# A change to a kernel

A Trainium2 kernel in raw Bass. Each change is traced through the code before it is run; then its result is given, and at the end why.

## The inputs

From the reference program:

~~~python
D_MODEL = 2048
BATCH = 1
SEQ = 512
DEPTH = 1
DEC_BATCH = 1
DEC_SEQ = 32
PAST_LEN = 512
CHUNK = 64
MIX_WIDTH = D_MODEL
A_DK = 64
A_DV = 2 * A_DK
A_HEADS = (MIX_WIDTH // 2) // A_DV
B_DH = 64
B_HEADS = (MIX_WIDTH // 2) // B_DH
B_KV_HEADS = B_HEADS // 4
B_GROUP = B_HEADS // B_KV_HEADS
WINDOW = 128
WINDOW_CHUNKS = WINDOW // CHUNK
D_FF = ((11 * D_MODEL // 4) + 127) // 128 * 128
CONV_W = 3
Q_BLOCK = 128
EPS = 1e-6
NEG = -1e30
A_QW = A_HEADS * 2 * A_DK
A_KW = A_HEADS * 2 * A_DK
A_VW = A_HEADS * A_DV
B_QW = B_HEADS * B_DH
B_KW = B_KV_HEADS * B_DH
B_VW = B_KV_HEADS * B_DH
IN_WIDTH = A_QW + A_KW + A_VW + B_QW + B_KW + B_VW
IN_SPLITS = [A_QW, A_QW + A_KW, A_QW + A_KW + A_VW, A_QW + A_KW + A_VW + B_QW,
             A_QW + A_KW + A_VW + B_QW + B_KW]
kernel_name = 'hybrid_diffattn_sinkswa_convffn_stream'
~~~

The reference program's inputs, by name, type and shape:

~~~text
x_prompt: float32 [1, 512, 2048]
x_sample: float32 [1, 32, 2048]
cache_a_k: float32 [1, 1, 512, 8, 128]
cache_a_v: float32 [1, 1, 512, 8, 128]
cache_b_k: float32 [1, 1, 128, 4, 64]
cache_b_v: float32 [1, 1, 128, 4, 64]
state_conv: float32 [1, 1, 2, 11264]
c_prompt: float32 [1, 2048]
c_sample: float32 [1, 2048]
w_mod: float32 [1, 2048, 12288]
b_mod: float32 [1, 12288]
g_attn: float32 [1, 2048]
w_in: float32 [1, 2048, 4608]
lambda_q1: float32 [1, 64]
lambda_k1: float32 [1, 64]
lambda_q2: float32 [1, 64]
lambda_k2: float32 [1, 64]
subln_g: float32 [1, 128]
sinks: float32 [1, 16]
w_out: float32 [1, 2048, 2048]
g_ffn: float32 [1, 2048]
w_up: float32 [1, 2048, 11264]
conv_w: float32 [1, 3, 11264]
conv_b: float32 [1, 11264]
w_down: float32 [1, 5632, 2048]
g_final: float32 [2048]
~~~

## The kernel

This version passes the check below. Parts that the changes do not touch are left out, as marked.

~~~python
from contextlib import ExitStack
import concourse.bass as bass
from concourse import mybir
F32 = mybir.dt.float32
F32R = mybir.dt.float32r
ALU = mybir.AluOpType
ACT = mybir.ActivationFunctionType
AX = mybir.AxisListType
P = 128
D = 2048
KT = D // P
TP, TS = 512, 32
T = TP + TS
QT = TP // P
# ... lines 15 to 17 left out
BLK = 8
CW = BLK * P
NR = 4
NW = 4
PAST = 512
CHUNK = 64
A_HEADS, A_DK, A_DV = 8, 64, 128
# ... lines 25 to 27 left out
DFF = 5632
FT = DFF // P
GRP = 4
NG = FT // GRP
EPS = 1e-6
LAMBDA_INIT = 0.2
NEG_LARGE = -2.0 ** 110
LOWEST = -3.0e38
ZSLABS = 36
ZH = 2 * ZSLABS
OH = 2 * KT
MOD_FIRST = 4
# ... lines 40 to 46 stand in the diff
def slope_b(h):
    return 2.0 ** (-8.0 * (h + 1) / B_HEADS)
SLABS = [(x, h) for h in range(A_HEADS) for x in "qkv"]
# ... lines 50 to 52 left out
SLAB_OF = {x: s for s, x in enumerate(SLABS)}
# ... lines 54 to 65 left out
    for u, first in ((0, 54), (1, 56), (2, 58), (4, 66), (5, 68), (6, 70)):
# ... lines 67 to 99 left out
def pv_blocks(t):
# ... lines 101 to 109 left out
    first = (P, 0, 0, [(129 * e, P, "new", 0, 64 * e, 64, 64 * e, P * e) for e in range(2)])
# ... lines 111 to 116 left out
for _k, (_hf, _p, _n, _t, _x) in enumerate(SLOTS):
    if _k and SLOTS[_k - 1][3] is not None and has_out(SLOTS[_k - 1][3]):
        BANK6.append(("p", SLOTS[_k - 1][3]))
    if _x:
        BANK6.append(("x",) + _x)
USE6 = {x: n + 1 for n, x in enumerate(BANK6)}
OUTS = [t for t in range(len(TURNS)) if has_out(t)]
OUT_COUNT = {t: n + 1 for n, t in enumerate(OUTS)}
OUT_A = {t: n + 1 for n, t in enumerate([t for t in OUTS if is_a(t)])}
OUT_B = {t: n + 1 for n, t in enumerate([t for t in OUTS if not is_a(t)])}
# ... lines 127 to 133 stand in the diff
    if _hf + 2 < ZH + OH:
        STREAM.append(("w", _hf + 2))
RAW_OF = {x: r for r, x in enumerate(STREAM)}
# ... lines 137 to 141 left out
LOADED = {}
_count = [0] * NR
for _r, _x in enumerate(STREAM):
    _count[_r % NR] += 16 * (chunk_dmas(_x[1]) if _x[0] == "w" else 1)
# ... lines 146 to 152 stand in the diff
F_BANKS = (0, 6, 4)
def build(nc, A, O):
    w_in, w_out, w_mod = A["w_in"][0], A["w_out"][0], A["w_mod"][0]
    w_up, w_down = A["w_up"][0], A["w_down"][0]
    scratch = nc.dram_tensor("x_transposed", (KT, P, T), F32, kind="Internal").ap()
    ctx = ExitStack()
    with ctx:
        def on(stack, name, shape, dt=F32):
            return stack.enter_context(nc.sbuf_tensor(name, shape, dt))
# ... lines 162 to 170 stand in the diff
        mod = on(ctx, "mod", [P, MOD_TILES, 2])
        cs = on(ctx, "cs", [P, KT, 2])
        ident = on(ctx, "ident", [P, P])
        ones = on(ctx, "ones", [P, P])
        tiny = on(ctx, "tiny", [P, 16])
        sinks = on(ctx, "sinks", [P, B_HEADS])
        stats = on(ctx, "stats", [P, 4, 20])
# ... lines 178 to 184 stand in the diff
        x_hi = on(ctx, "x_hi", [P, KT, T], F32R)
# ... lines 186 to 193 stand in the diff
        zq = [on(st1, f"zq{i}", [P, T]) for i in range(2)]
        zk = [on(st1, f"zk{i}", [P, T]) for i in range(2)]
        zv = on(st1, "zv", [P, T])
# ... lines 197 to 210 left out
        gsub = on(st1, "gsub", [P, P])
# ... lines 212 to 224 left out
        st3.close()
        ps = ctx.enter_context(nc.psum_tensor("ps", [P, 8, 512], F32))
        psw = ps[:, :, :].rearrange("p b n -> p (b n)")
        def bank(b, n=1):
            return psw[:, 512 * b:512 * (b + n)]
        G = [bank(0), bank(1)]
# ... lines 231 to 237 stand in the diff
        sq_ok, ss_ok, sd_ok, rs_ok = sem("sq_ok"), sem("ss_ok"), sem("sd_ok"), sem("rs_ok")
        m_used, m_late, mod_ok = sem("m_used"), sem("m_late"), sem("mod_ok")
        n_mul, n_aff, n_hi, x_ok = sem("n_mul"), sem("n_aff"), sem("n_hi"), sem("x_ok")
        act_own, dve_own, pool_own = sem("act_own"), sem("dve_own"), sem("pool_own")
        s_hi, s_lo = sem("s_hi"), sem("s_lo")
        g_done, g_free = sem("g_done"), sem("g_free")
        lam_dot, lam_exp, small_ok = sem("lam_dot"), sem("lam_exp"), sem("small_ok")
        tab_ok = sem("tab_ok")
        t_score, t_ttr, t_exp, t_comb = sem("t_score"), sem("t_ttr"), sem("t_exp"), sem("t_comb")
        b6_done, b6_free = sem("b6_done"), sem("b6_free")
        t_pv, t_o, t_rstd, t_on_a, t_on_b = sem("t_pv"), sem("t_o"), sem("t_rstd"), sem("t_on_a"), sem("t_on_b")
        t_ot, t_otev = sem("t_ot"), sem("t_otev")
        st_k, st_v, ld_pk, ld_pv = sem("st_k"), sem("st_v"), sem("ld_pk"), sem("ld_pv")
        xr = [sem(f"xr{i}") for i in range(4)]
        u_done, u_ev, c_gate, c_val, c_silu, y_mul, y_hi_ok, y_ok = (
            sem(x) for x in ("u_done", "u_ev", "c_gate", "c_val", "c_silu", "y_mul", "y_hi_ok", "y_ok"))
        d_done, d_ev = sem("d_done"), sem("d_ev")
        f_mul, f_t, f_eva, f_evd, store = sem("f_mul"), sem("f_t"), sem("f_eva"), sem("f_evd"), sem("store")
        uc_t, uc_ev = sem("uc_t"), sem("uc_ev")
        ld_sub, st_win, st_conv = sem("ld_sub"), sem("st_win"), sem("st_conv")
        ext_ok, cv_ok = sem("ext_ok"), sem("cv_ok")
        block = ctx.enter_context(nc.Block())
        def w_in_cols(s):
# ... lines 261 to 264 left out
            if x == "q":
                head = 2 * B_GROUP * m + (i - A_HEADS) % 4
                return [(base + B_DH * head, B_DH), (base + B_DH * (head + B_GROUP), B_DH)]
# ... lines 268 to 295 stand in the diff
                elif x[1] < ZH:
                    s, half = x[1] // 2, x[1] % 2
                    at = 0
                    for c0, n in w_in_cols(s):
                        src = w_in[1024 * half:1024 * half + 1024, c0:c0 + n]
                        sp.dma_start(dst[:, :, at:at + n], src.rearrange("(k p) n -> p k n", p=P)
                                     ).then_inc(ld_raw[slot], 16)
                        at += n
                else:
                    n, half = (x[1] - ZH) // 2, x[1] % 2
                    if half == 0:
                        sp.dma_start(dst, w_out[0:1024, P * n:P * n + P].rearrange("(k p) n -> p k n", p=P)
                                     ).then_inc(ld_raw[slot], 16)
                    else:
                        for u in range(2):
                            for m in range(2):
                                r0 = 1024 + 512 * m + 256 * u
                                src = w_out[r0:r0 + 256, P * n:P * n + P]
                                sp.dma_start(dst[64 * u:64 * u + 64, 4 * m:4 * m + 4, :],
                                             src.rearrange("(i p) n -> p i n", p=64)
                                             ).then_inc(ld_raw[slot], 16)
            def up(c, nth, j, k, base):
                slot = c % NR
                sp.wait_ge(s_lo, nth - NR + 1)
                sp.dma_start(w_raw[slot][:, :].rearrange("p (k n) -> p k n", n=P),
                             w_up[1024 * k:1024 * k + 1024, bass.ds(base + P * j, P)]
                             .rearrange("(k p) n -> p k n", p=P)).then_inc(ld_raw[slot], 16)
            def down(c, nth, g, n0_):
                slot = c % NR
                sp.wait_ge(s_lo, nth - NR + 1)
                sp.dma_start(w_raw[slot][:, :].rearrange("p (k n) -> p k n", n=256),
                             w_down[bass.ds(g * (GRP * P), GRP * P), P * n0_:P * n0_ + 256]
# ... lines 328 to 342 stand in the diff
                sp.dma_start(O["y_p"][0, :, 512 * q:512 * q + 512].rearrange("(t p) n -> p t n", p=P),
                             y_nat[:, 0:QT, 512 * q:512 * q + 512]).then_inc(store, 16)
                sp.dma_start(O["y_s"][0, :, 512 * q:512 * q + 512],
                             y_nat[0:TS, QT, 512 * q:512 * q + 512]).then_inc(store, 16)
            sp.wait_ge(store, 16 * 8)
        @block.gpsimd
        def _(pool):
            own = [0]
            def step(ins):
                own[0] += 1
                ins.then_inc(pool_own, 1)
                pool.wait_ge(pool_own, own[0])
            pool.memset(ones[:, :], 1.0).then_inc(consts, 1)
            step(pool.memset(ident[:, :], 0.0))
            pool.affine_select(out=ident[:, :], in_=ident[:, :], compare_op=ALU.not_equal, fill=1.0, base=0,
# ... lines 358 to 363 stand in the diff
                if item == "p":
                    return
                if item == "s":
                    lo = 0 if ki < A_HEADS else P - TS
                    for x, b, sm in (("v", v_nat[ki % 2], st_v), ("k", k_nat, st_k)):
                        if ki < A_HEADS:
                            dst = O[f"a{x}_s"][0, 0, :, ki, :]
                        else:
                            m = ki - A_HEADS
                            dst = O[f"b{x}_s"][0, 0, lo:, 2 * m:2 * m + 2, :].rearrange("t h d -> t (h d)")
                        pool.dma_start(dst, b[0:TS, 4 * P:5 * P]).then_inc(sm, 16)
                elif ki < A_HEADS:
                    dst = O[f"a{item}_p"][0, 0, :, ki, :].rearrange("(t p) d -> p t d", p=P)
                    pool.dma_start(dst, buf[:, 0:512].rearrange("p (t d) -> p t d", d=P)).then_inc(sem_, 16)
                else:
                    m = ki - A_HEADS
                    dst = O[f"b{item}_p"][0, 0, :, 2 * m:2 * m + 2, :].rearrange("t h d -> t (h d)")
# ... lines 381 to 452 left out
            for r in range(4):
                dst = O["conv_p" if r < 2 else "conv_s"][0, 0, r % 2, :].rearrange("(j p) -> j p", p=P)
                pool.dma_start(dst, u_rows[0:2 * FT, r, :]).then_inc(st_conv, 16)
# ... lines 456 to 458 left out
        def _(act):
            own = [0]
            def step(ins):
                own[0] += 1
# ... lines 463 to 470 stand in the diff
            act.dma_start(rows[2 * KT:3 * KT, GT, :], tiled(A["g_final"])).then_inc(ld_rows, 16)
            for i in range(3):
                act.dma_start(rows[0:2 * FT, CONV_W + i, :], tiled(A["conv_w"][0, i])).then_inc(ld_rows, 16)
            act.dma_start(rows[0:2 * FT, CONV_B, :], tiled(A["conv_b"][0])).then_inc(ld_rows, 16)
            for i in range(2):
                act.dma_start(rows[0:2 * FT, STATE + i, :], tiled(A["state_conv"][0, 0, i])).then_inc(ld_rows, 16)
# ... lines 477 to 494 stand in the diff
                    act.wait_ge(x_ok, KT * 2 * n + kt - 1)
                for a, c, g in ((0, TP, 0), (TP, TS, 1)):
                    ins = act.activation(h[:, a:a + c], src[:, a:a + c], ACT.Identity,
                                         bias=mod[:, shift_row + kt, g:g + 1],
# ... lines 499 to 518 stand in the diff
                    act.wait_ge(b6_done, USE6[("p", pt)])
                    if pv_blocks(pt)[0][0] == P:
                        n = P * len(pv_blocks(pt)[0][3])
                        act.activation(probsT[:, 0:n], B6[:, 0:n], ACT.Copy).then_inc(b6_free, 1)
                    else:
                        act.activation(probsT[:, 0:P], B6[:, 0:P], ACT.Copy)
                        act.activation(probsT[0:TS, P:P + TS], B6[0:TS, P:P + TS], ACT.Copy).then_inc(b6_free, 1)
# ... lines 526 to 531 left out
                if t is not None:
                    act.wait_ge(t_ttr, t + 1)
                    st = stats[:, t % 4, :]
# ... lines 535 to 643 left out
            for kt in range(0, KT, 2):
                act.wait_ge(f_t, kt + 1)
                b = F_BANKS[kt % 3]
                act.activation(y_nat[:, 0:QT, P * kt:P * kt + P],
                               bank(b)[:, :].rearrange("p (t n) -> p t n", n=P), ACT.Copy)
                act.activation(y_nat[0:TS, QT, P * kt:P * kt + P], bank(b + 1)[0:TS, 0:P], ACT.Copy
                               ).then_inc(f_eva, 1)
        @block.vector
        def _(dve):
            own = [0]
            def step(ins):
# ... lines 655 to 668 stand in the diff
                    return
                step(dve.tensor_tensor(sq, x[:, kt, :], x[:, kt, :], ALU.mult))
                ins = dve.tensor_tensor(acc, acc, sq, ALU.add)
                if kt == KT - 1:
# ... lines 673 to 694 stand in the diff
            def normalise(n, x, t, h, rstd):
                def mul(kt):
                    dve.tensor_tensor(t[kt % 2], x[:, kt, :], rstd, ALU.mult).then_inc(n_mul, 1)
                mul(0)
                for kt in range(KT):
                    if kt + 1 < KT:
                        mul(kt + 1)
# ... lines 702 to 719 stand in the diff
                buf = zq[i % 2] if x == "q" else zk[i % 2] if x == "k" else zv
                a, n = HALF[hf % 2]
                ins = dve.tensor_scalar(buf[:, a:a + n], G[hf % 2][:, 0:n], SCALE if x == "q" else 1.0, None, ALU.mult)
                j = hf - MOD_FIRST
                if 0 <= j < MOD_TILES - MOD_EARLY:
                    tile = MOD_EARLY + j
                    ins = dve.tensor_scalar(mod[:, tile, :], G[hf % 2][:, H0:H0 + 2], cols[:, BT, tile:tile + 1], None,
                                            ALU.add)
                ins.then_inc(g_free, 1)
            def softmax_max(t):
# ... lines 730 to 732 left out
                st, sb, segs = stats[:, t % 4, :], scores[t % 2], segments(t)
# ... lines 734 to 737 left out
                for np_, pc, sc, n, tc, e, _q, _k, c in segs:
                    first = LOWEST if is_a(t) else sinks[0:np_, head(e):head(e) + 1]
# ... lines 740 to 772 left out
            for k, (hf, part, parts, t, item) in enumerate(SLOTS):
# ... lines 774 to 791 left out
                if hf is None:
                    for kt in TAIL_SPLITS[k - TAIL]:
                        dve.wait_ge(n_hi, KT + kt + 1)
                        dve.tensor_tensor(x_lo[:, kt, :], oT[:, kt, :], x_hi[:, kt, :].bitcast(F32), ALU.subtract
                                          ).then_inc(x_ok, 1)
                if t is not None and has_out(t):
                    combine(t)
                if pt is not None and is_a(pt):
                    dve.wait_ge(t_rstd, OUT_A[pt])
# ... lines 801 to 807 stand in the diff
                                                   scalar=mod[:, gate + n, g:g + 1], in1=x1[:, n, a:a + m],
                                                   op0=ALU.mult, op1=ALU.add)
                return ins
            for hf in range(ZH, ZH + OH):
                if hf + 2 < FC0:
# ... lines 813 to 817 left out
                gated(n, h, G[h], GT_A).then_inc(g_free, 1)
                if h:
                    dve.wait_ge(g_free, hf + 1)
# ... lines 821 to 831 stand in the diff
                ins = dve.memset(ext[x][:, 0:2], 0.0)
            ins.then_inc(d_ev, 4)
            def conv(x, J, done):
                tile = J + FT * x
                dve.tensor_copy(ext[x][:, TP + 2:TP + 4], cols[:, STATE:STATE + 2, bass.ds(tile, 1)]
# ... lines 837 to 841 left out
                dve.tensor_scalar(cv[x][:, :], ext[x][:, 2:T + 4], w(2), cols[:, CONV_B, bass.ds(tile, 1)],
                                  ALU.mult, ALU.add).then_inc(cv_ok, 1)
# ... lines 844 to 852 left out
            def hidden(J, par, jj, f, has_down, last):
# ... lines 854 to 873 left out
                for a, n, g in ((0, TP, 0), (TP, TS, 1)):
                    ins = dve.tensor_tensor(y_lo[par][:, jj, a:a + n], cv[1][:, a + 2 * g:a + 2 * g + n],
# ... lines 876 to 886 left out
            for n in range(8):
                if n >= 2:
                    lo_ffn((LAST_DOWN + n, None))
                for q in range(4 * (n % 2), 4 * (n % 2) + 4):
                    down_out(q, n // 2, GRP * (NG - 1) + n // 2)
                    if q % 2:
                        dve.wait_ge(d_ev, 4 + 8 * (GRP * (NG - 1) + n // 2) + q + 1)
                        add_square(4 * (n // 2) + q // 2, x1, cv[0][:, 0:T], cv[1][:, 0:T])
            inverse(2, ext[0][:, 0:T])
            for kt in range(KT):
                if kt >= 2:
                    dve.wait_ge(f_t, kt - 1)
                dve.scalar_tensor_tensor(out=cv[kt % 2][:, 0:T], in0=x1[:, kt, :], scalar=cols[:, GT, 2 * KT + kt:2 * KT + kt + 1],
                                         in1=ext[0][:, 0:T], op0=ALU.mult, op1=ALU.mult).then_inc(f_mul, 1)
                if kt >= 2 and kt % 2 == 0 or kt == KT - 1:
                    for o in ([kt - 1] if kt < KT - 1 else [kt]):
                        dve.wait_ge(f_t, o + 1)
                        b = F_BANKS[o % 3]
                        dve.tensor_copy(y_nat[:, 0:QT, P * o:P * o + P],
                                        bank(b)[:, :].rearrange("p (t n) -> p t n", n=P))
# ... lines 907 to 940 stand in the diff
                return pe.matmul(out[:, 0:n], lo_w, hi_x, start=False, stop=last)
            def late_mod(j, hf):
                for part in range(2):
                    x = ("mod", j, part)
                    raw = RAW_OF[x] % NR
                    pe.wait_ge(ld_raw[raw], LOADED[x])
                    for k in range(BLK):
                        mm = pe.matmul(G[hf % 2][:, H0:H0 + 2], w_raw[raw][:, P * k:P * k + P], cs[:, BLK * part + k, :],
                                       start=(part == 0 and k == 0), stop=(part == 1 and k == BLK - 1))
                mm.then_inc(m_late, 1)
            def tiles(hf, kts):
                s, h = hf // 2, hf % 2
                a, n = HALF[h]
                for kt in kts:
                    c = 2 * s + kt // BLK
                    if kt == 0:
                        if hf >= 2:
                            pe.wait_ge(g_free, hf - 1)
# ... lines 959 to 965 stand in the diff
                    mm = products(G[h], n, w_hi[c % NW][:, w], w_lo[c % NW][:, w], x_hi[:, kt, a:a + n],
                                  x_lo[:, kt, a:a + n], kt == 0, kt == KT - 1)
                    if kt == KT - 1:
                        mm.then_inc(g_done, 1)
            def z_ready(ki_or_qi, what):
                pe.wait_ge(g_free, 2 * SLAB_OF[(what, ki_or_qi)] + 2)
            def score(t):
# ... lines 973 to 978 left out
                for np_, pc, _sc, _n, _tc, e, q0, keys, _c in segments(t):
                    r = slice(64 * e, 64 * e + 64)
                    for src, k0, n in keys:
# ... lines 982 to 984 left out
                        mm = pe.matmul(S[t % 2][0:np_, pc:pc + n], zq[qi % 2][r, q0:q0 + np_], kk, start=True, stop=True)
# ... lines 986 to 1023 left out
            def kv_item(ki, x):
# ... lines 1025 to 1029 left out
                elif x == "s":
                    pe.transpose(B6[0:TS, 0:P], zv[:, TP:T], ident[:, :])
                    mm = pe.transpose(B6[0:TS, P:2 * P], zk[ki % 2][:, TP:T], ident[:, :])
                elif x == "p":
                    pe.wait_ge(ld_pk, 16 * (ki + 1))
                    for t in range(4 if ki < A_HEADS else 1):
                        mm = pe.transpose(B6[:, P * t:P * t + P], past_k[:, P * t:P * t + P], ident[:, :])
                else:
                    for t in range(0 if ki < A_HEADS else 3, QT):
                        mm = pe.transpose(B6[:, P * t:P * t + P], zk[ki % 2][:, P * t:P * t + P], ident[:, :])
                mm.then_inc(b6_done, 1)
            for k, (hf, part, parts, t, item) in enumerate(SLOTS):
# ... lines 1042 to 1055 left out
                if hf is not None:
                    tiles(hf, range(n * part + n // 2, n * part + n))
            for hf in range(ZH, ZH + OH):
                tiles(hf, range(KT))
            sum_squares(1, n2[1])
# ... lines 1061 to 1067 stand in the diff
                        pe.wait_ge(u_ev, J * 4 + (2 * x + h - 3))
                    for kt in range(KT):
                        c = f[0] + 2 * x + kt // BLK
                        if kt % BLK == 0 and h == 0:
                            lo_ready((c, f[1]))
                        if isinstance(J, int) and J == 0 and x == 0 and h == 0:
                            pe.wait_ge(x_ok, 2 * KT + kt + 1)
                        w = slice(P * (kt % BLK), P * (kt % BLK) + P)
                        mm = products(bank(2 * x + h), n, w_hi[c % NW][:, w], w_lo[c % NW][:, w], x_hi[:, kt, a:a + n],
                                      x_lo[:, kt, a:a + n], kt == 0, kt == KT - 1)
                    mm.then_inc(u_done, 1)
            def down(Jd, f, par):
                for q in range(8):
                    c, nn, h = f[0] + q // 4, q % 4 // 2, q % 2
                    if q % 4 == 0:
                        lo_ready((c, f[1]))
                    pe.wait_ge(d_ev, Jd * 8 + (q + 1))
                    a, n = HALF[h]
                    for kt in range(GRP):
                        w = slice(256 * kt + P * nn, 256 * kt + P * nn + P)
                        mm = products(bank(4 + q % 4), n, w_hi[c % NW][:, w], w_lo[c % NW][:, w], y_hi[par][:, kt, a:a + n],
                                      y_lo[par][:, kt, a:a + n], kt == 0, kt == GRP - 1)
                    mm.then_inc(d_done, 1)
# ... lines 1091 to 1131 left out
def kernel(**inputs):
# ... lines 1133 to 1136 left out
    arrays, A, O = {}, {}, {}
# ... lines 1138 to 1140 left out
        A[name] = nc.dram_tensor(f"in_{name}", a.shape, mybir.dt.from_np(a.dtype), kind="ExternalInput").ap()
    for name, shape in _OUTS:
        O[name] = nc.dram_tensor(f"out_{name}", shape, F32, kind="ExternalOutput").ap()
# ... lines 1144 to 1146 left out
~~~

## The check

Each version is built for the chip and then run in the instruction-level simulator with its race detector on. The run must end, and the outputs must be finite and agree with the reference within bounds. A version can fail by a data race, a semaphore race, a deadlock, NaN or inf, wrong values, a read of memory that it has not written, or a refusal by the build. The simulator fills memory that was never written with NaN and refuses most reads of bytes that still belong to an earlier tile.

## Change 1, to the kernel above

~~~diff
--- before.py
+++ after.py
@@ -40,7 +40,12 @@
 MOD_EARLY = 32
 MOD_TILES = 96
 SH_A, SC_A, GT_A, SH_F, SC_F, GT_F = range(0, MOD_TILES, KT)
-MR = 4
+EG = 512
+EGT = EG // P
+E_GROUPS = MOD_EARLY // EGT
+EK = CW // EG
+EPG = KT // EK
+EC = E_GROUPS * EPG
 TAB = 640
 def slope_a(h):
     return 2.0 ** (-8.0 * (h + 1) / A_HEADS)
@@ -127,7 +132,13 @@
 def prev_out(k, back):
     t = SLOTS[k - back][3] if k >= back else None
     return t if t is not None and has_out(t) else None
-STREAM = [("w", 0), ("w", 1)]
+X_AT = 8
+SUM_AT = X_AT + KT + 2
+LAG = NW
+NORM_AT = {32 + 2 * k if k < 4 else 40 + 2 * (k - 4) if k < 8 else 56 + 2 * (k - 8): k for k in range(12)}
+def early_tile(g):
+    return (SC_A if g % 2 else SH_A) + EGT * (g // 2)
+STREAM = [("e", _e) for _e in range(EC)] + [("w", 0), ("w", 1)]
 for _hf in range(ZH + OH):
     if MOD_FIRST <= _hf < MOD_FIRST + MOD_TILES - MOD_EARLY:
         STREAM += [("mod", _hf - MOD_FIRST, 0), ("mod", _hf - MOD_FIRST, 1)]
@@ -146,7 +157,8 @@
     LOADED[_x] = _count[_r % NR]
 FFN_RAW = list(_count)
 FC0 = ZH + OH
-assert len(STREAM) % NR == FC0 % NR == 0
+SC0 = EC + FC0
+assert len(STREAM) % NR == FC0 % NR == EC % NR == 0
 LOOP_CHUNKS = 2 * GRP * 6
 LAST_DOWN = 4 * GRP + LOOP_CHUNKS * (NG - 1) // 2
 ROW_COUNTS = [2 * KT, MOD_TILES, 3 * KT] + [2 * FT] * 6
@@ -162,9 +174,6 @@
         def sem(name):
             return ctx.enter_context(nc.semaphore(name))
         w_raw = [on(ctx, f"w_raw{i}", [P, CW]) for i in range(NR)]
-        early = ExitStack()
-        x_nat = [on(early, f"x_nat{i}", [P, D]) for i in range(QT)]
-        early.close()
         w_hi = [on(ctx, f"w_hi{i}", [P, CW], F32R) for i in range(NW)]
         w_lo = [on(ctx, f"w_lo{i}", [P, CW], F32R) for i in range(NW)]
         cols = on(ctx, "cols", [P, 9, P])
@@ -178,7 +187,7 @@
         eps, minus_half, neg_lam = tiny[:, 0:1], tiny[:, 1:2], tiny[:, 2:3]
         CT, BT, GT, CONV_W, CONV_B, STATE = 0, 1, 2, 3, 6, 7
         early = ExitStack()
-        wm = [on(early, f"wm{i}", [P, KT, 256]) for i in range(MR)]
+        x_nat = [on(early, f"x_nat{i}", [P, D]) for i in range(QT + 1)]
         early.close()
         y_nat = on(early, "y_nat", [P, QT + 1, D])
         early.close()
@@ -186,8 +195,12 @@
         x_lo = on(ctx, "x_lo", [P, KT, T], F32R)
         st0 = ExitStack()
         xT = on(st0, "xT", [P, KT, T])
-        x_nat.append(on(st0, "x_nat_sample", [P, D]))
-        n0 = [on(st0, f"n0_{x}", [P, T]) for x in ("sq", "acc", "rstd", "t0", "t1", "h0", "h1")]
+        n0_sq = [on(st0, f"n0_sq{i}", [P, T]) for i in range(2)]
+        n0_acc, n0_rstd = on(st0, "n0_acc", [P, T]), on(st0, "n0_rstd", [P, T])
+        lam = [on(st0, f"lambda{i}", [P, A_DK]) for i in range(4)]
+        c_parts = on(st0, "c_parts", [P, KT, 4], F32R)
+        mod_rows = [on(st0, f"mod_rows{i}", [P, EG]) for i in range(2)]
+        pair = on(st0, "pair", [P, 2])
         rows = on(st0, "rows", [P, 9, P])
         st0.close()
         st1 = ExitStack()
@@ -231,7 +244,9 @@
         S = [bank(2, 2), bank(4, 2)]
         B6, B7 = bank(6), bank(7)
         ld_x, ld_rows, ld_small, scratch_out = sem("ld_x"), sem("ld_rows"), sem("ld_small"), sem("scratch_out")
-        ld_m = [sem(f"ld_m{i}") for i in range(MR)]
+        ld_c, c_hi, c_lo = sem("ld_c"), sem("c_hi"), sem("c_lo")
+        e_ev, e_t, e_tev = sem("e_ev"), sem("e_t"), sem("e_tev")
+        sq_mul, sq_add = sem("sq_mul"), sem("sq_add")
         ld_raw = [sem(f"ld_raw{i}") for i in range(NR)]
         consts, rows_t, rows_ev, cs_ok = sem("consts"), sem("rows_t"), sem("rows_ev"), sem("cs_ok")
         xt_t, xt_ev = sem("xt_t"), sem("xt_ev")
@@ -268,28 +283,24 @@
             return [(base + B_HEADS * B_DH + (256 if x == "v" else 0) + P * m, P)]
         @block.sync
         def _(sp):
-            for t in range(QT):
-                sp.dma_start(x_nat[t][:, :], A["x_prompt"][0, P * t:P * t + P, :]).then_inc(ld_x, 16)
-            sp.dma_start(x_nat[QT][0:TS, :], A["x_sample"][0]).then_inc(ld_x, 16)
-            for c in range(MOD_EARLY // 2):
-                if c == 6:
+            for r, x in enumerate(STREAM):
+                slot = r % NR
+                if r == SUM_AT + 2:
                     sp.wait_ge(xt_ev, KT)
                     sp.dma_start(scratch.rearrange("k p t -> p k t"), xT[:, :, :]).then_inc(scratch_out, 16)
-                if c >= MR:
-                    sp.wait_ge(m_used, c - MR + 1)
-                sp.dma_start(wm[c % MR][:, :, :],
-                             w_mod[:, 256 * c:256 * c + 256].rearrange("(k p) n -> p k n", p=P)
-                             ).then_inc(ld_m[c % MR], 16)
-            for r, x in enumerate(STREAM):
-                slot = r % NR
                 if r >= NR:
                     old = STREAM[r - NR]
-                    if old[0] == "w":
-                        sp.wait_ge(s_lo, old[1] + 1)
+                    if old[0] != "mod":
+                        sp.wait_ge(s_lo, old[1] + 1 + (EC if old[0] == "w" else 0))
                     else:
                         sp.wait_ge(m_late, old[1] + 1)
                 dst = w_raw[slot][:, :].rearrange("p (k n) -> p k n", n=P)
-                if x[0] == "mod":
+                if x[0] == "e":
+                    c0, r0 = P * early_tile(x[1] // EPG), EK * P * (x[1] % EPG)
+                    sp.dma_start(w_raw[slot][:, :].rearrange("p (k n) -> p k n", n=EG),
+                                 w_mod[r0:r0 + EK * P, c0:c0 + EG].rearrange("(k p) n -> p k n", p=P)
+                                 ).then_inc(ld_raw[slot], 16)
+                elif x[0] == "mod":
                     c0 = P * (MOD_EARLY + x[1])
                     src = w_mod[1024 * x[2]:1024 * x[2] + 1024, c0:c0 + P]
                     sp.dma_start(dst, src.rearrange("(k p) n -> p k n", p=P)).then_inc(ld_raw[slot], 16)
@@ -328,15 +339,15 @@
                              .rearrange("(k p) n -> p k n", p=P)).then_inc(ld_raw[slot], 16)
             for j in range(GRP):
                 for n in range(4):
-                    up(4 * j + n, FC0 + 4 * j + n, j, n % 2, DFF * (n // 2))
+                    up(4 * j + n, SC0 + 4 * j + n, j, n % 2, DFF * (n // 2))
             with sp.Fori(0, NG - 1) as i:
                 for jj in range(GRP):
                     for n in range(4):
-                        up(6 * jj + n, i * 24 + (FC0 + 16 + 6 * jj + n), (i + 1) * GRP + jj, n % 2, DFF * (n // 2))
+                        up(6 * jj + n, i * 24 + (SC0 + 16 + 6 * jj + n), (i + 1) * GRP + jj, n % 2, DFF * (n // 2))
                     for n in range(2):
-                        down(6 * jj + 4 + n, i * 24 + (FC0 + 16 + 6 * jj + 4 + n), i, 4 * jj + 2 * n)
+                        down(6 * jj + 4 + n, i * 24 + (SC0 + 16 + 6 * jj + 4 + n), i, 4 * jj + 2 * n)
             for n in range(8):
-                down(n, FC0 + 16 + 24 * (NG - 1) + n, NG - 1, 2 * n)
+                down(n, SC0 + 16 + 24 * (NG - 1) + n, NG - 1, 2 * n)
             for q in range(4):
                 sp.wait_ge(f_eva, 2 * (q + 1))
                 sp.wait_ge(f_evd, 2 * (q + 1))
@@ -358,6 +369,17 @@
                                pattern=[[-1, P]], channel_multiplier=1).then_inc(consts, 1)
             pool.memset(eps, EPS).then_inc(consts, 1)
             pool.memset(minus_half, -0.5).then_inc(consts, 1)
+            pool.wait_ge(consts, 4)
+            pool.tensor_tensor(pair[0:4, :], ident[0:4, 0:2], ident[0:4, 2:4], ALU.add).then_inc(consts, 1)
+            for kt in range(KT):
+                pool.wait_ge(xt_ev, kt + 1)
+                if kt >= 2:
+                    pool.wait_ge(sq_add, max(1, kt - 2))
+                pool.tensor_tensor(n0_sq[kt % 2][:, :], xT[:, kt, :], xT[:, kt, :], ALU.mult).then_inc(sq_mul, 1)
+            pool.wait_ge(scratch_out, 16)
+            pool.wait_ge(rs_ok, 1)
+            for kt in range(KT):
+                pool.tensor_tensor(xT[:, kt, :], xT[:, kt, :], n0_rstd[:, :], ALU.mult).then_inc(n_mul, 1)
             def natural(ki, item):
                 sem_, buf = (st_v, v_nat[ki % 2]) if item == "v" else (st_k, k_nat)
                 pool.wait_ge(b6_free, USE6[("x", ki, item)])
@@ -463,8 +485,8 @@
                 ins.then_inc(act_own, 1)
                 act.wait_ge(act_own, own[0])
             tiled = lambda a: a.rearrange("(k p) -> k p", p=P)
-            act.dma_start(rows[0:KT, 0, :], tiled(A["c_prompt"][0])).then_inc(ld_rows, 16)
-            act.dma_start(rows[KT:2 * KT, 0, :], tiled(A["c_sample"][0])).then_inc(ld_rows, 16)
+            act.dma_start(rows[0:KT, 0, :], tiled(A["c_prompt"][0])).then_inc(ld_c, 16)
+            act.dma_start(rows[KT:2 * KT, 0, :], tiled(A["c_sample"][0])).then_inc(ld_c, 16)
             act.dma_start(rows[0:MOD_TILES, BT, :], tiled(A["b_mod"][0])).then_inc(ld_rows, 16)
             act.dma_start(rows[0:KT, GT, :], tiled(A["g_attn"][0])).then_inc(ld_rows, 16)
             act.dma_start(rows[KT:2 * KT, GT, :], tiled(A["g_ffn"][0])).then_inc(ld_rows, 16)
@@ -477,18 +499,19 @@
             bc = lambda a: a.partition_broadcast(P).rearrange("p a n -> p (a n)")
             act.dma_start(sinks[:, :], bc(A["sinks"])).then_inc(ld_small, 16)
             for i, x in enumerate(("q1", "k1", "q2", "k2")):
-                act.dma_start(n0[2 + i][:, 0:A_DK], bc(A[f"lambda_{x}"])).then_inc(ld_small, 16)
+                act.dma_start(lam[i][:, :], bc(A[f"lambda_{x}"])).then_inc(ld_small, 16)
+            for t in range(QT):
+                act.dma_start(x_nat[t][:, :], A["x_prompt"][0, P * t:P * t + P, :]).then_inc(ld_x, 16)
+            act.dma_start(x_nat[QT][0:TS, :], A["x_sample"][0]).then_inc(ld_x, 16)
             act.wait_ge(rows_ev, 1)
             act.activation(cs[:, :, :].rearrange("p k g -> p g k"),
                            cols[:, CT, 0:2 * KT].rearrange("p (g k) -> p g k", g=2), ACT.Silu).then_inc(cs_ok, 1)
-            for kt in range(KT):
-                act.wait_ge(xt_t, kt + 1)
-                act.activation(xT[:, kt, :], bank(2 * (kt % 2), 2)[:, 0:T], ACT.Copy).then_inc(xt_ev, 1)
-            act.wait_ge(lam_dot, 2)
-            act.activation(tiny[:, 4:6], tiny[:, 6:8], ACT.Exp).then_inc(lam_exp, 1)
+            act.wait_ge(cs_ok, 1)
+            act.activation(c_parts[:, :, 0:2], cs[:, :, :], ACT.Copy).then_inc(c_hi, 1)
+            act.wait_ge(consts, 5)
             def root(n, dst):
                 act.wait_ge(ss_ok, n + 1)
-                act.activation(dst, bank(4, 2)[:, 0:T], ACT.Sqrt, bias=eps, scale=1.0 / D).then_inc(sd_ok, 1)
+                act.activation(dst, bank(4 if n else 0, 2)[:, 0:T], ACT.Sqrt, bias=eps, scale=1.0 / D).then_inc(sd_ok, 1)
             def affine(n, kt, src, h, scale_row, shift_row):
                 act.wait_ge(n_mul, KT * n + kt + 1)
                 if kt >= 2:
@@ -499,20 +522,57 @@
                                          scale=mod[:, scale_row + kt, g:g + 1])
                 step(ins)
                 act.activation(x_hi[:, kt, :], h[:, 0:T], ACT.Copy).then_inc(n_hi, 1)
-            act.wait_ge(consts, 4)
-            root(0, n0[2][:, :])
-            act.wait_ge(mod_ok, 1)
-            for kt in range(KT):
-                affine(0, kt, n0[3 + kt % 2], n0[5 + kt % 2], SC_A, SH_A)
             def hi(c, raw, count):
                 act.wait_ge(ld_raw[raw], count)
                 act.activation(w_hi[c % NW][:, :], w_raw[raw][:, :], ACT.Copy).then_inc(s_hi, 1)
             def hi_early(c):
                 if c >= NW:
                     act.wait_ge(g_done, 2 * ((c - NW) // 2) + 2)
+                else:
+                    act.wait_ge(m_used, EC - NW + c + 1)
                 hi(c, RAW_OF[("w", c)] % NR, LOADED[("w", c)])
+            def group_out(g):
+                act.wait_ge(m_used, EPG * (g + 1))
+                if g >= 2:
+                    act.wait_ge(e_t, g - 1)
+                act.activation(mod_rows[g % 2][0:4, :], bank(7 - g % 2)[0:4, :], ACT.Copy).then_inc(e_ev, 1)
+            def scale_shift(kt):
+                act.wait_ge(n_mul, kt + 1)
+                act.wait_ge(mod_ok, kt // EGT + 1)
+                for a, c, g in ((0, TP, 0), (TP, TS, 1)):
+                    ins = act.activation(xT[:, kt, a:a + c], xT[:, kt, a:a + c], ACT.Identity,
+                                         bias=mod[:, SH_A + kt, g:g + 1], scale=mod[:, SC_A + kt, g:g + 1])
+                ins.then_inc(n_aff, 1)
+            def h_hi(kt):
+                act.wait_ge(n_aff, kt + 1)
+                act.activation(x_hi[:, kt, :], xT[:, kt, :], ACT.Copy).then_inc(n_hi, 1)
+            for e in range(EC):
+                if e >= NW:
+                    act.wait_ge(m_used, e - NW + 1)
+                hi(e, e % NR, LOADED[("e", e)])
+                if e % EPG == LAG - 1 and e >= EPG:
+                    group_out(e // EPG - 1)
+                kt = e - X_AT - LAG + 1
+                if 0 <= kt < KT:
+                    act.wait_ge(xt_t, kt + 1)
+                    act.activation(xT[:, kt, :], bank(2 * (kt % 2), 2)[:, 0:T], ACT.Copy).then_inc(xt_ev, 1)
+                if e == X_AT:
+                    act.wait_ge(lam_dot, 2)
+                    act.activation(tiny[:, 4:6], tiny[:, 6:8], ACT.Exp).then_inc(lam_exp, 1)
+                if e == SUM_AT + LAG:
+                    root(0, n0_rstd[:, :])
+                if e in NORM_AT:
+                    scale_shift(NORM_AT[e])
+                if e - 1 in NORM_AT:
+                    h_hi(NORM_AT[e - 1])
             hi_early(0)
             hi_early(1)
+            group_out(E_GROUPS - 1)
+            for kt in range(len(NORM_AT), KT):
+                scale_shift(kt)
+                if kt > len(NORM_AT):
+                    h_hi(kt - 1)
+            h_hi(KT - 1)
             for k, (hf, part, parts, t, item) in enumerate(SLOTS):
                 pt, pp = prev_out(k, 1), prev_out(k, 2)
                 if pt is not None and is_a(pt):
@@ -655,14 +715,14 @@
                 own[0] += 1
                 ins.then_inc(dve_own, 1)
                 dve.wait_ge(dve_own, own[0])
-            dve.wait_ge(rows_t, len(ROW_COUNTS))
-            for i, n in enumerate(ROW_COUNTS):
+            def row_out(i):
+                n = ROW_COUNTS[i]
+                dve.wait_ge(rows_t, i + 1)
                 dve.tensor_copy(cols[:, i, 0:n], psw[:, 2048 + P * i:2048 + P * i + n]).then_inc(rows_ev, 1)
-            dve.wait_ge(ld_small, 80)
-            for i in range(2):
-                a, b = n0[2 + 2 * i], n0[3 + 2 * i]
-                dve.tensor_tensor_reduce(a[:, 0:A_DK], a[:, 0:A_DK], b[:, 0:A_DK], 1.0, 0.0, ALU.mult, ALU.add,
-                                         tiny[:, 6 + i:7 + i]).then_inc(lam_dot, 1)
+            row_out(0)
+            dve.wait_ge(c_hi, 1)
+            dve.tensor_tensor(c_parts[:, :, 2:4], cs[:, :, :], c_parts[:, :, 0:2].bitcast(F32), ALU.subtract
+                              ).then_inc(c_lo, 1)
             def add_square(kt, x, sq, acc):
                 if kt == 0:
                     step(dve.tensor_tensor(acc, x[:, 0, :], x[:, 0, :], ALU.mult))
@@ -673,22 +733,12 @@
                     ins.then_inc(sq_ok, 1)
                 else:
                     step(ins)
-            for kt in range(KT):
-                dve.wait_ge(xt_ev, kt + 1)
-                add_square(kt, xT, n0[0][:, :], n0[1][:, :])
-            dve.wait_ge(lam_exp, 1)
-            step(dve.tensor_tensor(tiny[:, 3:4], tiny[:, 5:6], tiny[:, 4:5], ALU.subtract))
-            step(dve.tensor_scalar(neg_lam, tiny[:, 3:4], -LAMBDA_INIT, None, ALU.add))
-            def scales(row, g_row):
+            def scales(row, g_row, count):
                 for g in range(2):
-                    ins = dve.scalar_tensor_tensor(out=mod[:, row:row + KT, g], in0=mod[:, row:row + KT, g], scalar=1.0,
-                                                   in1=cols[:, GT, g_row:g_row + KT], op0=ALU.add, op1=ALU.mult)
+                    ins = dve.scalar_tensor_tensor(out=mod[:, row:row + count, g], in0=mod[:, row:row + count, g],
+                                                   scalar=1.0, in1=cols[:, GT, g_row:g_row + count],
+                                                   op0=ALU.add, op1=ALU.mult)
                 ins.then_inc(mod_ok, 1)
-            dve.wait_ge(m_used, MOD_EARLY // 2)
-            for g in range(2):
-                ins = dve.tensor_tensor(mod[:, 0:MOD_EARLY, g], B7[:, g:2 * MOD_EARLY:2], cols[:, BT, 0:MOD_EARLY], ALU.add)
-            step(ins)
-            scales(SC_A, 0)
             def inverse(n, x):
                 dve.wait_ge(sd_ok, n + 1)
                 step(dve.reciprocal(x, x))
@@ -702,18 +752,63 @@
                     dve.wait_ge(n_hi, KT * 2 * n + kt + 1)
                     dve.tensor_tensor(x_lo[:, kt, :], h[kt % 2], x_hi[:, kt, :].bitcast(F32), ALU.subtract
                                       ).then_inc(x_ok, 1)
-            inverse(0, n0[2][:, :])
-            normalise(0, xT, [n0[3][:, :], n0[4][:, :]], [n0[5][:, :], n0[6][:, :]], n0[2][:, :])
-            dve.wait_ge(scratch_out, 16)
-            dve.wait_ge(ld_sub, 16)
-            dve.tensor_scalar(gsub[:, :], gsub[:, :], 1.0 - LAMBDA_INIT, None, ALU.mult).then_inc(small_ok, 1)
-            dve.wait_ge(small_ok, 1)
             def lo(c, raw, nth):
                 dve.wait_ge(s_hi, nth + 1)
                 dve.tensor_tensor(w_lo[c % NW][:, :], w_raw[raw][:, :], w_hi[c % NW][:, :].bitcast(F32), ALU.subtract
                                   ).then_inc(s_lo, 1)
+            def group_mod(g):
+                t0 = early_tile(g)
+                dve.wait_ge(e_t, g + 1)
+                for st in range(2):
+                    ins = dve.tensor_tensor(mod[:, t0:t0 + EGT, st], bank(5)[:, 2 * t0 + st:2 * (t0 + EGT):2],
+                                            cols[:, BT, t0:t0 + EGT], ALU.add)
+                ins.then_inc(e_tev, 1)
+                if g % 2:
+                    dve.wait_ge(e_tev, g + 1)
+                    scales(t0, t0 - SC_A, EGT)
+            def h_lo(kt):
+                dve.wait_ge(n_hi, kt + 1)
+                dve.tensor_tensor(x_lo[:, kt, :], xT[:, kt, :], x_hi[:, kt, :].bitcast(F32), ALU.subtract
+                                  ).then_inc(x_ok, 1)
+            for e in range(EC):
+                lo(e, e % NR, e)
+                if e == 4:
+                    dve.wait_ge(rows_t, len(ROW_COUNTS))
+                    for i in range(1, len(ROW_COUNTS)):
+                        row_out(i)
+                if e == 5:
+                    dve.wait_ge(ld_small, 80)
+                    for i in range(2):
+                        a, b = lam[2 * i], lam[2 * i + 1]
+                        dve.tensor_tensor_reduce(a[:, :], a[:, :], b[:, :], 1.0, 0.0, ALU.mult, ALU.add,
+                                                 tiny[:, 6 + i:7 + i]).then_inc(lam_dot, 1)
+                if e == X_AT + 2:
+                    dve.wait_ge(lam_exp, 1)
+                    step(dve.tensor_tensor(tiny[:, 3:4], tiny[:, 5:6], tiny[:, 4:5], ALU.subtract))
+                    step(dve.tensor_scalar(neg_lam, tiny[:, 3:4], -LAMBDA_INIT, None, ALU.add))
+                kt = e - X_AT - LAG
+                if 1 <= kt < KT:
+                    dve.wait_ge(sq_mul, kt + 1)
+                    if kt > 1:
+                        dve.wait_ge(sq_add, kt - 1)
+                    ins = dve.tensor_tensor(n0_acc[:, :], n0_sq[0][:, :] if kt == 1 else n0_acc[:, :],
+                                            n0_sq[kt % 2][:, :], ALU.add)
+                    ins.then_inc(sq_ok if kt == KT - 1 else sq_add, 1)
+                if e == SUM_AT + LAG:
+                    dve.wait_ge(sd_ok, 1)
+                    dve.reciprocal(n0_rstd[:, :], n0_rstd[:, :]).then_inc(rs_ok, 1)
+                if e % EPG == LAG + 2 and e >= EPG:
+                    group_mod(e // EPG - 1)
+                if e - 1 in NORM_AT:
+                    h_lo(NORM_AT[e - 1])
+            group_mod(E_GROUPS - 1)
+            for kt in range(len(NORM_AT), KT):
+                h_lo(kt)
+            dve.wait_ge(ld_sub, 16)
+            dve.tensor_scalar(gsub[:, :], gsub[:, :], 1.0 - LAMBDA_INIT, None, ALU.mult).then_inc(small_ok, 1)
+            dve.wait_ge(small_ok, 1)
             def lo_early(c):
-                lo(c, RAW_OF[("w", c)] % NR, c)
+                lo(c, RAW_OF[("w", c)] % NR, EC + c)
             def z_out(hf):
                 dve.wait_ge(g_done, hf + 1)
                 x, i = SLABS[hf // 2]
@@ -801,7 +896,7 @@
                     n = pv_blocks(pt)[0][0]
                     dve.scalar_tensor_tensor(out=o_norm[0:n, 0:P], in0=o_raw[0:n, :], scalar=stats[0:n, pt % 4, 19:20],
                                              in1=gsub[0:n, :], op0=ALU.mult, op1=ALU.mult).then_inc(t_on_a, 1)
-            scales(SC_F, KT)
+            scales(SC_F, KT, KT)
             def gated(n, h, b, gate):
                 for a, m, g in PIECES[h]:
                     ins = dve.scalar_tensor_tensor(out=x1[:, n, a:a + m], in0=b[:, a - HALF[h][0]:a - HALF[h][0] + m],
@@ -821,11 +916,11 @@
                     add_square(n, x1, n2[0][:, :], n2[1][:, :])
             def lo_ffn(f):
                 n, i = f
-                lo(n, n % NR, FC0 + n if i is None else i * LOOP_CHUNKS + (FC0 + n))
+                lo(n, n % NR, SC0 + n if i is None else i * LOOP_CHUNKS + (SC0 + n))
             lo_ffn((0, None))
             lo_ffn((1, None))
             inverse(1, n2[2][:, :])
-            dve.wait_ge(mod_ok, 2)
+            dve.wait_ge(mod_ok, KT // EGT + 1)
             normalise(1, x1, [cv[0][:, 0:T], cv[1][:, 0:T]], [ext[0][:, 0:T], ext[1][:, 0:T]], n2[2][:, :])
             dve.wait_ge(x_ok, 3 * KT)
             for x in range(2):
@@ -907,34 +1002,60 @@
                         dve.tensor_copy(y_nat[0:TS, QT, P * o:P * o + P], bank(b + 1)[0:TS, 0:P]).then_inc(f_evd, 1)
         @block.tensor
         def _(pe):
-            pe.wait_ge(consts, 2)
-            pe.wait_ge(ld_rows, 16 * 12)
-            for i, n in enumerate(ROW_COUNTS):
+            def row(i):
+                n = ROW_COUNTS[i]
                 pe.transpose(psw[:, 2048 + P * i:2048 + P * i + n], rows[0:n, i, :], ident[0:n, 0:n]).then_inc(rows_t, 1)
-            pe.wait_ge(ld_x, 16 * (QT + 1))
-            for kt in range(KT):
-                if kt >= 2:
-                    pe.wait_ge(xt_ev, kt - 1)
-                b = bank(2 * (kt % 2), 2)
-                for t in range(QT):
-                    pe.transpose(b[:, P * t:P * t + P], x_nat[t][:, P * kt:P * kt + P], ident[:, :])
-                pe.transpose(b[:, TP:T], x_nat[QT][0:TS, P * kt:P * kt + P], ident[0:TS, 0:TS]).then_inc(xt_t, 1)
+            pe.wait_ge(consts, 5)
+            pe.wait_ge(ld_c, 32)
+            row(0)
             def sum_squares(n, acc):
                 pe.wait_ge(sq_ok, n + 1)
-                pe.matmul(bank(4), ones[:, :], acc[:, 0:TP], start=True, stop=True)
-                pe.matmul(bank(5)[:, 0:TS], ones[:, :], acc[:, TP:T], start=True, stop=True).then_inc(ss_ok, 1)
-            pe.wait_ge(cs_ok, 1)
-            for c in range(MOD_EARLY // 2):
-                if c == 10:
-                    pe.wait_ge(rows_ev, 9)
-                    sum_squares(0, n0[1])
-                pe.wait_ge(ld_m[c % MR], 16 * (c // MR + 1))
-                for j in range(2):
-                    col = 2 * (2 * c + j)
-                    for kt in range(KT):
-                        mm = pe.matmul(B7[:, col:col + 2], wm[c % MR][:, kt, P * j:P * j + P], cs[:, kt, :],
-                                       start=(kt == 0), stop=(kt == KT - 1))
+                b = 4 if n else 0
+                pe.matmul(bank(b), ones[:, :], acc[:, 0:TP], start=True, stop=True)
+                pe.matmul(bank(b + 1)[:, 0:TS], ones[:, :], acc[:, TP:T], start=True, stop=True).then_inc(ss_ok, 1)
+            def group_columns(g):
+                pe.wait_ge(e_ev, g + 1)
+                if g:
+                    pe.wait_ge(e_tev, g)
+                for t in range(EGT):
+                    col = 2 * (early_tile(g) + t)
+                    mm = pe.matmul(bank(5)[:, col:col + 2], mod_rows[g % 2][0:4, P * t:P * t + P], pair[0:4, :],
+                                   start=True, stop=True)
+                mm.then_inc(e_t, 1)
+            pe.wait_ge(c_lo, 1)
+            for e in range(EC):
+                g, first = e // EPG, e % EPG == 0
+                if first and g >= 2:
+                    pe.wait_ge(e_ev, g - 1)
+                if e == EPG:
+                    pe.wait_ge(rows_ev, len(ROW_COUNTS))
+                pe.wait_ge(s_lo, e + 1)
+                for k in range(EK):
+                    kt = EK * (e % EPG) + k
+                    for part in (w_hi, w_lo):
+                        mm = pe.matmul(bank(7 - g % 2)[0:4, :], c_parts[:, kt, :], part[e % NW][:, EG * k:EG * k + EG],
+                                       start=(kt == 0 and part is w_hi), stop=(kt == KT - 1 and part is w_lo))
                 mm.then_inc(m_used, 1)
+                if e == 3:
+                    pe.wait_ge(ld_rows, 16 * 10)
+                    for i in range(1, len(ROW_COUNTS)):
+                        row(i)
+                kt = e - X_AT
+                if 0 <= kt < KT:
+                    if kt == 0:
+                        pe.wait_ge(ld_x, 16 * (QT + 1))
+                    if kt >= 2:
+                        pe.wait_ge(xt_ev, kt - 1)
+                    b = bank(2 * (kt % 2), 2)
+                    for t in range(QT):
+                        pe.transpose(b[:, P * t:P * t + P], x_nat[t][:, P * kt:P * kt + P], ident[:, :])
+                    pe.transpose(b[:, TP:T], x_nat[QT][0:TS, P * kt:P * kt + P], ident[0:TS, 0:TS]).then_inc(xt_t, 1)
+                if e == SUM_AT + 2:
+                    pe.wait_ge(xt_ev, KT)
+                    sum_squares(0, n0_acc)
+                if e % EPG == LAG and e >= EPG:
+                    group_columns(g - 1)
+            group_columns(E_GROUPS - 1)
             def products(out, n, hi_w, lo_w, hi_x, lo_x, first, last):
                 pe.matmul(out[:, 0:n], hi_w, hi_x, start=first, stop=False)
                 pe.matmul(out[:, 0:n], hi_w, lo_x, start=False, stop=False)
@@ -959,7 +1080,7 @@
                         if MOD_FIRST <= hf < MOD_FIRST + MOD_TILES - MOD_EARLY:
                             late_mod(hf - MOD_FIRST, hf)
                     if kt % BLK == 0 and h == 0:
-                        pe.wait_ge(s_lo, c + 1)
+                        pe.wait_ge(s_lo, EC + c + 1)
                     if hf in (0, ZH):
                         pe.wait_ge(x_ok, (KT if hf else 0) + kt + 1)
                     w = slice(P * (kt % BLK), P * (kt % BLK) + P)
@@ -1061,7 +1182,7 @@
             pe.wait_ge(g_free, ZH + OH)
             def lo_ready(f):
                 n, i = f
-                pe.wait_ge(s_lo, FC0 + n + 1 if i is None else i * LOOP_CHUNKS + (FC0 + n + 1))
+                pe.wait_ge(s_lo, SC0 + n + 1 if i is None else i * LOOP_CHUNKS + (SC0 + n + 1))
             def up(J, f, x):
                 for h, (a, n) in enumerate(HALF):
                     if not isinstance(J, int) or J:
~~~

### Trace

1. Hunks in order.
- Constants: EG=512, EGT=4, E_GROUPS=8, EK=2, EPG=8, EC=64; MR removed.
- X_AT=8, SUM_AT=26, LAG=4, NORM_AT keys 32..38, 40..46, 56..62; STREAM gains 64 "e" chunks; SC0=168.
- SBUF: x_nat (5 tiles) moves under x_hi/x_lo; st0 gains n0_sq, n0_acc, n0_rstd, lam, c_parts (F32R), mod_rows, pair.
- Semaphores ld_c, c_hi, c_lo, e_ev, e_t, e_tev, sq_mul, sq_add; ld_m removed.
- SP: "e" loads into w_raw, scratch store at r=28, s_lo offsets by EC.
- Pool: pair, squares, in-place xT*rstd (n_mul).
- ACT: x loads, c_parts hi, e loop, group_out from banks 7/6, root(0) from banks 0-1, scale_shift, h_hi.
- DVE: row_out, c_parts lo, e loop, group_mod from bank 5, h_lo.
- PE: early matmuls into banks 7/6, group_columns into bank 5, sum_squares(0) into banks 0-1.

2. Counts. s_hi and s_lo reach 64 after the e loops, so `lo(c, ..., EC + c)`, `EC + c + 1` and SC0 agree. At r=64, old is ("e",60) and SP waits s_lo>=61. STREAM length: 64+2+128+102=296, divisible by 4. mod_ok: scales at g=1,3,5,7 gives 4, SC_F gives 5 = `KT // EGT + 1`. n_mul, n_hi and x_ok each gain 16 in the first phase, as before. ld_rows now has 1+3+3+1+2=10 DMAs, matching `16 * 10`. n_aff is newly incremented; the printed affine uses `step(ins)`, and any other n_aff use would be in lines left out.

3. w_hi/w_lo reuse. hi(e) waits `m_used, e - NW + 1`; lo(e) follows through s_hi; PE waits `s_lo, e + 1`. hi_early(0) waits m_used>=61 for slot 0 (last used by e=60); hi_early(1) waits 62. Closed.

4. Deadlock, first trips. PE needs c_lo: row(0), row_out(0), Silu, c_hi, c_lo, a chain with no cycle. DVE e=4 waits rows_t>=9, issued at PE e=3, which needs s_lo>=4 and the ten `ld_rows` DMAs. PE e=8 waits rows_ev>=9 from DVE e=4. PE transposes kt=2 at e=10 wait xt_ev>=1, made at ACT e=11, whose hi needs m_used>=8. The lag holds for every kt. group_out(0) at ACT e=11 needs m_used>=8; group_columns(0) at PE e=12; group_mod(0) at DVE e=14. No cycle.

5. Deadlock, middle. sum_squares at PE e=28 waits sq_ok from DVE e=27 (kt=15), which needs xt_ev=16 from ACT e=26. root at ACT e=30 follows hi(30) (m_used>=27). DVE e=30 waits sd_ok. SP r=28 waits xt_ev>=16, needing chunks up to 26 only. scale_shift(0) at e=32 needs mod_ok>=1 (DVE e=22). k=4 at e=40 needs group_mod(3) at DVE e=38, which needs PE e=36 and group_out(3) at ACT e=35. k=8 at e=56 needs DVE e=54. In the tail, group_out(7), group_columns(7), group_mod(7) and scale_shift(12) chain forward. The run can end.

6. PSUM. Rows occupy psw 2048..3200: banks 4, 5 and the start of 6. Does row_out(0) on bank 4 collide with row(1..3)? c_lo comes after row_out(0) through rows_ev, cs_ok and c_hi, and PE waits for it before e=0. g=0 writes bank 7; bank 6 first at e=8, behind `rows_ev, len(ROW_COUNTS)`; bank 5 at e=12, later still. Bank 7/6 reuse waits `e_ev, g - 1`; bank 5 reuse waits `e_tev, g`. sum_squares(0) waits `xt_ev, KT` before banks 0-1. tiles(0) rewrites bank 0 behind x_ok>=1, which descends from root through rs_ok, n_mul, n_aff and n_hi. Closed.

7. mod and biases. early_tile gives 0,16,4,20,...,12,28, covering tiles 0..31. Shift tiles of group g-1 are written before the `e_tev, g + 1` wait that precedes scales, so mod_ok orders them for scale_shift. cols reads on DVE are ordered by PE's rows_ev wait through e_t. pair sums rows 0,2 and 1,3, matching c_parts columns hi0, hi1, lo0, lo1.

8. Overlap x_nat with x_hi/x_lo. First x_hi write is h_hi(0), after n_mul, rs_ok, ss_ok and xt_ev=16, so all transposes are complete. xT in place: pool waits `scratch_out, 16` and `rs_ok, 1`; ACT and DVE go through n_mul, n_aff, n_hi. Closed.

9. n0_sq double buffer. Pool wait: `pool.wait_ge(sq_add, max(1, kt - 2))`. DVE at kt=j reads `n0_sq[j % 2]` (both buffers at j=1) and raises sq_add to j (at j=15 it raises sq_ok instead).
- kt=2 writes n0_sq[0], last read at j=1; needs 1, waits 1. Good.
- kt=3 writes n0_sq[1], last read at j=1; waits 1. Good.
- kt=4 writes n0_sq[0], read at j=2; waits 2. Good.
- kt=15 writes n0_sq[1], read at j=13; waits 13. Good.
DVE waits `sq_mul, kt + 1`, and its own accumulation waits `sq_add, kt - 1`. PE reads n0_acc behind sq_ok. Closed.

10. Among the removed waits: `inverse(0, ...)`, `normalise(0, ...)`, DVE's `wait_ge(scratch_out, 16)`, `act.wait_ge(consts, 4)`. consts is now 5 on ACT and PE. scratch_out is inherited through pool. The new reciprocal does `.then_inc(rs_ok, 1)`. Does inverse also increment rs_ok? The printed part ends at `step(dve.reciprocal(x, x))` and the hunk seems to join directly to normalise, so no other increment of rs_ok is printed. Tail of st0: the `gsub` load under ld_sub lies in lines left out. gsub is in st1; its offset follows allocations that are also left out, and its gate is not printed. z_out writes into zq follow g_done, and tiles(0) waits x_ok for every kt, so xT reads are finished.

11. Tail of mod_rows and pair against st1. group_columns(7) precedes mod_ok=4, then x_ok 13..16, then g_done 1. Buffers written after z_out are ordered behind it. Pool table writes come after its xT multiplies in the queue; those lines are left out.

12. Operand legality. c_parts is written as F32R by ACT and DVE, like x_hi and x_lo, and read with F32R weights: M=4, N=512, one bank. group_columns is plain fp32 with K=4, N=2. Pool touches SBUF only; its pair inputs both start at partition 0. On F32R with four columns the Trainium skill does not say. Space: st0 drops x_nat_sample and three n0 tiles (about 14.7 KB) and adds about 5.4 KB; x_nat is 40 KiB under the 68 KiB of x_hi/x_lo. No growth.

13. Semaphore thresholds. ld_c 32, ld_x 80 and ld_small 80 are full totals. ld_raw keeps one chunk in flight per slot. n_mul 1..16 comes from pool alone, later from DVE behind the whole phase. Neighbouring same-engine reads (cs_ok before c_parts, n_aff before h_hi, e_tev before scales) each carry a wait.

14. Weighing. No printed line shows a fault. The riskiest new accesses are the n0_sq rewrite, closed by `max(1, kt - 2)`, and bank 6 under the row transposes, closed by `if e == EPG: pe.wait_ge(rows_ev, len(ROW_COUNTS))`. Residual risk lies in unprinted st1 writes over st0, now that pool and DVE finish phase 0 differently. A pass is expected.

Verdict before the run: it passes the check (chance of passing: 62 in 100).

### Result

The version passed the check.

## Why change 1 passed

A near version failed with a data race:

~~~text
PsumBankConflict: PSUM bank conflict (core 0): DVE READ(ps) and the earlier PE WRITE(ps) both use PSUM bank 4, partitions 0-31, and nothing orders them: the earlier instruction is PE instruction #20 and engine DVE is only synchronized with PE instructions through #18.
Prior Instruction I-7484 :  PE Matmult out=[dt.float32@ps_set+2432:[[4096, 128], [1, 88]]] in=[dt.float32@ident_set:[[128, 88], [1, 88]], dt.float32@rows_set+384:[[1152, 88], [1, 128]]] start_tensor_calc=True stop_tensor_calc=True is_transpose=True tile_size=(128, 128) tile_position=(0, 0)  update:S[rows_t]++1
[cut]
~~~

From that version to this one:

~~~diff
--- before.py
+++ after.py
@@ -774,4 +774,5 @@
                 lo(e, e % NR, e)
                 if e == 4:
+                    dve.wait_ge(rows_t, len(ROW_COUNTS))
                     for i in range(1, len(ROW_COUNTS)):
                         row_out(i)
~~~

The weak place is the new split of the row evacuation. `row(i)` and `row_out(i)` both address `psw[:, 2048 + P * i:...]`, so rows 0 to 3 share bank 4 and rows 4 to 7 share bank 5. The wait inside `row_out`, `dve.wait_ge(rows_t, i + 1)`, orders a copy only after its own transpose and the earlier ones, not after the later ones.

The rule comes from the Trainium skill, "PSUM — Partial Sum Buffer": two engines may not access one bank and quadrant at once, even on disjoint columns. The message enforces the same rule.

At `e == 4`, `dve.wait_ge(rows_t, len(ROW_COUNTS))` holds the eight remaining copies until all nine transposes have finished. The passing kernel had this wait ahead of its whole copy loop.

The near version lacks that line. On PE, `row(0)` is instruction 1, trips e=0..3 add 16 matmuls (2 to 17), and `row(1)`, `row(2)` and `row(3)` are 18, 19 and 20. I-7484 writes `ps_set+2432` over 88 columns, which is 2048+3·128, so it is `row(3)`, #20. DVE is synchronized through #18, which is `rows_t` = 2. The read is therefore likely `row_out(1)`, columns 2176 to 2271 of bank 4.

`row_out(0)` needs no such wait, because `pe.wait_ge(c_lo, 1)` stands between it and `row(1)`. On a chip: not run.

The trace in hindsight. The forecast held, but its reasons left the sharpest risk untested. Step 6 checked `row_out(0)` against rows 1 to 3, and banks 5 and 6 against their later reuse. It never checked `row_out(1)` onward against transposes still running in the same bank. Step 4 noted the `rows_t` ≥ 9 wait only as a deadlock question, and step 14 did not rank it.

One false figure, in step 6: "2048..3200". Row 8 ends at 3072+88 = 3160; the banks named are unchanged.

Steps 2, 10 and 11 rested on left-out lines (`n_aff`, the `gsub` load, pool table writes), and step 12 left F32R with four columns open. The pass settles these for the build and the simulator only.

To carry over. When a batch of PSUM evacuations gets per-item waits while PE writes several items into one bank, map each item to its bank. Then check that every read waits for all PE writes that can still be in flight in that bank, not only for its own columns.
